# A change to a kernel

A Trainium2 kernel in raw Bass. Each change is traced through the code before it is run; then its result is given, and at the end why.

## The inputs

From the reference program:

~~~python
D_MODEL = 1024
BATCH = 1
SEQ = 256
DEPTH = 2
CHUNK = 64
D_CONV = 1024
CONV_GROUPS = 16
CONV_WIDTH = 3
D_SSM = 512
SSM_GROUP = 16
N_SSM_GROUPS = D_SSM // SSM_GROUP
SSM_STATE = 64
N_BRANCH = 2
PROJ_WIDTH = 3 * D_CONV + D_SSM + N_BRANCH * D_MODEL
D_FF = 7 * D_MODEL // 2
N_EXPERTS = 8
TOP_K = 2
N_DENSE = (DEPTH + 1) // 2
N_MOE = DEPTH // 2
RMS_EPS = 1e-6
DT_MIN = 1e-3
DT_MAX = 1e-1
kernel_name = "hybrid_conv_s5_moe_encoder"
_drawn_inputs = setup_inputs
def setup_inputs(seed: int = 0) -> dict:
    key = jax.random.key(seed)
    ks = jax.random.split(key, 32)
    f32 = jnp.float32
    nrm = lambda k, shape, scale: jax.random.normal(k, shape, f32) * scale
    n_idx = jnp.arange(SSM_STATE, dtype=f32)
    ssm_a_re = -0.5 + nrm(ks[5], (DEPTH, N_SSM_GROUPS, SSM_STATE), 0.01)
    ssm_a_im = math.pi * n_idx + nrm(ks[6], (DEPTH, N_SSM_GROUPS, SSM_STATE), 0.01)
    ssm_log_dt = jax.random.uniform(ks[7], (DEPTH, N_SSM_GROUPS), f32,
                                    math.log(DT_MIN), math.log(DT_MAX))
    return {
        "x": nrm(ks[0], (BATCH, SEQ, D_MODEL), 1.0),
        "norm_mix": 1.0 + nrm(ks[1], (DEPTH, D_MODEL), 0.02),
        "w_in": nrm(ks[2], (DEPTH, D_MODEL, PROJ_WIDTH), D_MODEL ** -0.5),
        "b_in": nrm(ks[3], (DEPTH, PROJ_WIDTH), 0.02),
        "conv_w": nrm(ks[4], (DEPTH, CONV_WIDTH, D_CONV), CONV_WIDTH ** -0.5),
        "w_conv_out": nrm(ks[8], (DEPTH, D_CONV, D_MODEL), D_CONV ** -0.5),
        "ssm_a_re": ssm_a_re,
        "ssm_a_im": ssm_a_im,
        "ssm_log_dt": ssm_log_dt,
        "ssm_b_re": nrm(ks[9], (DEPTH, N_SSM_GROUPS, SSM_STATE, SSM_GROUP), (2 * SSM_GROUP) ** -0.5),
        "ssm_b_im": nrm(ks[10], (DEPTH, N_SSM_GROUPS, SSM_STATE, SSM_GROUP), (2 * SSM_GROUP) ** -0.5),
        "ssm_c_re": nrm(ks[11], (DEPTH, N_SSM_GROUPS, SSM_GROUP, SSM_STATE), SSM_STATE ** -0.5),
        "ssm_c_im": nrm(ks[12], (DEPTH, N_SSM_GROUPS, SSM_GROUP, SSM_STATE), SSM_STATE ** -0.5),
        "ssm_d": nrm(ks[13], (DEPTH, D_SSM), 1.0),
        "w_glu": nrm(ks[14], (DEPTH, D_SSM, 2 * D_MODEL), D_SSM ** -0.5),
        "w_o": nrm(ks[15], (DEPTH, D_MODEL, D_MODEL), D_MODEL ** -0.5),
        "norm_ffn": 1.0 + nrm(ks[16], (DEPTH, D_MODEL), 0.02),
        "dense_w_gate": nrm(ks[17], (N_DENSE, D_MODEL, D_FF), D_MODEL ** -0.5),
        "dense_w_up": nrm(ks[18], (N_DENSE, D_MODEL, D_FF), D_MODEL ** -0.5),
        "dense_w_down": nrm(ks[19], (N_DENSE, D_FF, D_MODEL), D_FF ** -0.5),
        "router_w": nrm(ks[20], (N_MOE, D_MODEL, N_EXPERTS), D_MODEL ** -0.5),
        "router_b": nrm(ks[21], (N_MOE, N_EXPERTS), 0.01),
        "moe_w_gate": nrm(ks[22], (N_MOE, N_EXPERTS, D_MODEL, D_FF), D_MODEL ** -0.5),
        "moe_w_up": nrm(ks[23], (N_MOE, N_EXPERTS, D_MODEL, D_FF), D_MODEL ** -0.5),
        "moe_w_down": nrm(ks[24], (N_MOE, N_EXPERTS, D_FF, D_MODEL), D_FF ** -0.5),
        "norm_final": 1.0 + nrm(ks[25], (D_MODEL,), 0.02),
    }
def setup_inputs(seed=0):
    import zlib
    import numpy as np
    out = dict(_drawn_inputs(seed))
    spreads = {}
    factors = {'ssm_a_re': 8.0, 'router_b': 3.848, 'norm_final': 2.802}
    for name, (base, spread) in spreads.items():
        noise = np.random.default_rng([zlib.crc32(name.encode()), seed]).standard_normal(out[name].shape)
        drawn = base * np.exp(spread * noise) if base else spread * noise
        out[name] = __import__('jax').numpy.asarray(drawn.astype(out[name].dtype))
    for name, factor in factors.items():
        out[name] = (out[name] * factor).astype(out[name].dtype)
    return out
~~~

## The kernel

This version passes the check below. Parts that the changes do not touch are left out, as marked.

~~~python
import concourse.bass as bass
from concourse import mybir
from contextlib import ExitStack
def hybrid_encoder_kernel(
    nc, x, norm_mix, w_in, b_in, conv_w, w_conv_out, ssm_a_re, ssm_a_im, ssm_log_dt,
    ssm_b_re, ssm_b_im, ssm_c_re, ssm_c_im, ssm_d, w_glu, w_o, norm_ffn,
    dense_w_gate, dense_w_up, dense_w_down, router_w, router_b,
    moe_w_gate, moe_w_up, moe_w_down, norm_final, out,
):
    F32, F32R, I32, U32 = mybir.dt.float32, mybir.dt.float32r, mybir.dt.int32, mybir.dt.uint32
    ALU, ACT, AX = mybir.AluOpType, mybir.ActivationFunctionType, mybir.AxisListType
    P = 128
    T = x.shape[1]
    D = x.shape[2]
    L = w_in.shape[0]
    KC = D // P
    TH = T // P
    F = dense_w_gate.shape[2]
    E = moe_w_gate.shape[1]
    NS = ssm_a_re.shape[2]
    G = ssm_a_re.shape[1]
    CG = ssm_b_re.shape[3]
    DS = G * CG
    NST = G * NS // P
    NU = DS // P
# ... lines 26 to 30 left out
    PV_ROWS = 120
    PV_DT = PV_ROWS
    PV_N = PV_ROWS + NST
# ... lines 34 to 36 left out
    INDEX = [KINDS[:s].count(k) for s, k in enumerate(KINDS)]
    AT = {(k, i): s for s, (k, i) in enumerate(zip(KINDS, INDEX))}
# ... lines 39 to 44 left out
    RAW, SPL = 6, 3
    BC_AT = [3, 2]
    BU_AT = [3 + 2 * q for q in range(8)]
    Y_AT = [7 + 2 * q for q in range(8)]
# ... lines 49 to 55 stand in the diff
    with ctx:
        def sb(name, shape, dt=F32):
            return ctx.enter_context(nc.sbuf_tensor(name, shape, dt))
        def sem(name):
# ... lines 60 to 63 left out
        FR = sb("fr", [P, 4 * 2048], F32R)
# ... lines 65 to 69 left out
        def v3(ap, a):
            return ap.rearrange("p (a n) -> p a n", a=a)
        hH, hL = v3(FR[:, 0:2048], KC), v3(FR[:, 2048:4096], KC)
        pH, pL = v3(FR[:, 4096:6144], KC), v3(FR[:, 6144:8192], KC)
        yH, yL = v3(FR[:, 0:1024], NU), v3(FR[:, 2048:3072], NU)
        fH, fL = v3(FR[:, 4096:5120], 4), v3(FR[:, 6144:7168], 4)
        xgH, xgL = v3(FR[:, 0:1024], KC), v3(FR[:, 1024:2048], KC)
        tH, tL = v3(FR[:, 2048:2560], 4), v3(FR[:, 2560:3072], 4)
        zeroR = FR[:, 3072:3200]
        xT = v3(take(2048), KC)
# ... lines 80 to 85 left out
        tmpD = take(512)
        tmpP = take(512)
        ytmp = take(768)
        BTr, BTi, CTr, CTi = (v3(take(512), NU) for _ in range(4))
        cT = v3(regC, KC)
        hf = cT
# ... lines 92 to 98 left out
        braw = [v3(regS[:, 256 * i:256 * i + 256], NST) for i in range(2)]
        craw = [v3(regS[:, 512 + 256 * i:768 + 256 * i], NU) for i in range(2)]
# ... lines 101 to 111 left out
        ident = sb("ident", [P, P])
        tri = sb("tri", [P, P])
        onesM = sb("ones", [P, P])
        iota = sb("iota", [P, P])
        par = sb("par", [P, 2])
        pid = sb("pid", [P, 1], I32)
        KL = L * NST
# ... lines 119 to 123 left out
        rw = sb("rw", [P, KC, E])
        nst = sb("nst", [P, 16])
        moe = sb("moe", [P, 64 + 16 * 8])
        rkI = v3(sb("rki", [P, 2 * 12])[:, :], 2)
        gI = v3(sb("gi", [P, 2 * 12])[:, :], 2)
        meta = sb("meta", [P, 4], I32)
        gcur = sb("gcur", [P, 2])
        gslot = sb("gslot", [P, 1])
        zb = sb("zb", [P, 12])
        ps = ctx.enter_context(nc.psum_tensor("ps", [P, 8, 512], F32))
        raw_full = [sem(f"raw_full{i}") for i in range(RAW)]
        hi_ready, lo_ready, unit_used = sem("hi_ready"), sem("lo_ready"), sem("unit_used")
        x_in, par_in, bc_in, out_done = sem("x_in"), sem("par_in"), sem("bc_in"), sem("out_done")
        late_in, zero_ready = sem("late_in"), sem("zero_ready")
        phase_ready, sq_sum, v_half = sem("phase_ready"), sem("sq_sum"), sem("v_half")
        consts = sem("consts")
        pool_chain, dve_chain, act_chain = sem("pool_chain"), sem("dve_chain"), sem("act_chain")
        ldt_ready = sem("ldt_ready")
        xt_ps, pv_ps, pv_ready, x_copied = sem("xt_ps"), sem("pv_ps"), sem("pv_ready"), sem("x_copied")
        bprep, cprep, bt_ps, ct_ps, bct_ready = (
            sem(n) for n in ("bprep", "cprep", "bt_ps", "ct_ps", "bct_ready"))
        sq_ready, stat_ps, diag_ready, bc_ps, hf_ready, hh_ready, hl_ready = (
            sem(n) for n in ("sq_ready", "stat_ps", "diag_ready", "bc_ps", "hf_ready", "hh_ready", "hl_ready"))
# ... lines 147 to 155 left out
        r_logit, r_diff, r_tanh, r_sel, r_rank, r_meta, ht_ps, ht_ready, xa_ps, acc_init = (
            sem(n) for n in ("r_logit", "r_diff", "r_tanh", "r_sel", "r_rank", "r_meta", "ht_ps",
                             "ht_ready", "xa_ps", "acc_init"))
        e_sel, e_pt_ps, e_pt, e_xg_ps, e_xgh, e_xgl = (
            sem(n) for n in ("e_sel", "e_pt_ps", "e_pt", "e_xg_ps", "e_xgh", "e_xgl"))
# ... lines 161 to 172 left out
        def split_hi(act, n0, rounds=None):
            slot, n = n0 % RAW, half_unit(n0, rounds)
            fills = 16 * (n0 // RAW + 1)
            act.wait_ge(raw_full[slot], fills if rounds is None else rounds * 16 + fills)
            if n0 >= SPL:
                act.wait_ge(unit_used, n - (SPL - 1))
            act.activation(whi[:, slot % SPL, :], raw[:, slot, :], ACT.Copy).then_inc(hi_ready, 1)
# ... lines 180 to 190 left out
        vst = v3(regU[:, 0:256], 2)
        def parameter_rows(eng, l):
            rows = [(PV_B, b_in[l], 44), (PV_NM, norm_mix[l], KC), (PV_NF, norm_ffn[l], KC), (PV_D, ssm_d[l], NU)]
            eng.dma_start(ytmp[0:NST, 2 * l:2 * l + 2], ssm_log_dt[l].rearrange("(r g) -> r g", g=2)).then_inc(par_in, 16)
# ... lines 195 to 197 left out
            for r0, src, k in rows:
                eng.dma_start(vst[r0:r0 + k, l, :], src.rearrange("(r p) -> r p", p=P)).then_inc(par_in, 16)
# ... lines 200 to 203 left out
        def _(sp):
# ... lines 205 to 255 left out
            sp.wait_ge(r_meta, 1)
# ... lines 257 to 261 left out
            for j in range(2):
                slot = (MOE0 + j) % RAW
                sp.wait_ge(lo_ready, n_over * ITEM + (MOE0 + E * ITEM + j - (RAW - 1)))
# ... lines 265 to 268 left out
            sp.wait_ge(out_done, 16 * TH)
        @block.gpsimd
        def _(pool):
            n_chain = [0]
            def link(ins):
                n_chain[0] += 1
                ins.then_inc(pool_chain, 1)
                pool.wait_ge(pool_chain, n_chain[0])
            def mark(ins):
                n_chain[0] += 1
                ins.then_inc(pool_chain, 1)
            pool.dma_start(xin, x[0].rearrange("(h p) d -> p h d", p=P)).then_inc(x_in, 16)
            link(pool.memset(ident[:, :], 0.0))
            pool.affine_select(out=ident[:, :], in_=ident[:, :], compare_op=ALU.not_equal, fill=1.0,
                               base=0, pattern=[[-1, P]], channel_multiplier=1).then_inc(consts, 1)
            pool.memset(onesM[:, :], 1.0).then_inc(consts, 1)
            link(pool.memset(tri[:, :], 1.0))
            pool.affine_select(out=tri[:, :], in_=tri[:, :], compare_op=ALU.is_gt, fill=0.0,
                               base=0, pattern=[[1, P]], channel_multiplier=-1).then_inc(consts, 1)
            pool.iota(iota[:, :], pattern=[[1, P]], base=0, channel_multiplier=0,
                      allow_small_or_imprecise_dtypes=True).then_inc(consts, 1)
            pool.iota(pid[:, :], pattern=[[0, 1]], base=0, channel_multiplier=1).then_inc(consts, 1)
# ... lines 291 to 303 left out
            def double(l, k, m0, m1):
                w = 1 << k
                m = min(m1 - m0, 256 // w)
                for t0 in range(m0, m1, m):
                    ts = slice(t0, t0 + m)
                    er = pwr[:, k, l * NST + t0:l * NST + t0 + m].unsqueeze(2).to_broadcast([P, m, w])
                    ei = pwi[:, k, l * NST + t0:l * NST + t0 + m].unsqueeze(2).to_broadcast([P, m, w])
# ... lines 311 to 314 left out
                    mark(pool.tensor_tensor(s1, c0, ei, ALU.mult))
                    mark(pool.tensor_tensor(ta, s0, ei, ALU.mult))
                    link(pool.tensor_tensor(tb, s0, er, ALU.mult))
# ... lines 318 to 333 stand in the diff
                    pool.wait_ge(rot_done, 8 * l)
                link(pool.memset(cosT[:, :, 0:1], 1.0))
                link(pool.memset(sinT[:, :, 0:1], 0.0))
                NH = NST // 2
                for k in range(7):
                    if k > 0:
                        power(l, k)
                    if k < 4:
                        double(l, k, 0, NST)
# ... lines 343 to 345 left out
                pool.nop().then_inc(tab_ready, 1)
                rest = [[(4, NH, NST)], [(5, NH, NST)], [(6, NH, NH + 4)], [(6, NH + 4, NST)]]
                double(l, *rest[0][0])
                if l:
                    for (piece,) in rest[1:]:
                        double(l, *piece)
                    pool.nop().then_inc(tab_ready, 1)
                    norm_sums(2 * l)
                for q in range(8):
# ... lines 355 to 373 left out
                    if l == 0 and q < 3:
                        double(l, *rest[q + 1][0])
                        if q == 2:
                            pool.nop().then_inc(tab_ready, 1)
                if l + 1 < L:
                    pool.wait_ge(y_ps, 8 * (l + 1))
                    for i, (w, c) in enumerate(((ssm_b_re, ssm_c_re), (ssm_b_im, ssm_c_im))):
                        pool.dma_start(braw[i], w[l + 1].rearrange("(m g) n c -> (g n) m c", g=2)).then_inc(late_in, 16)
                        pool.dma_start(craw[i], c[l + 1].rearrange("(j g) c n -> (g c) j n", j=NU)).then_inc(late_in, 16)
                if l + 1 == L:
                    pool.wait_ge(y_ps, 8 * L)
                    pool.dma_start(gfin, norm_final.rearrange("(a n) -> a n", a=1).to_broadcast([P, D])).then_inc(late_in, 16)
# ... lines 386 to 393 left out
                norm_sums(2 * l + 1)
            pool.wait_ge(yl_ready, L)
            pool.memset(zeroR.bitcast(F32), 0.0).then_inc(zero_ready, 1)
        @block.scalar
        def _(act):
            n_chain = [0]
            def link(ins):
                n_chain[0] += 1
# ... lines 402 to 412 stand in the diff
                        act.wait_ge(x_copied, i + 1)
                    elif v == 2:
                        act.wait_ge(f_out, i + 1)
                    else:
                        wait_for(act, psum_free(v // 2, AT["w", i]))
                    act.activation(cT[:, 2 * i:2 * i + 2, :], xT[:, 2 * i:2 * i + 2, :], ACT.Square).then_inc(sq_ready, 1)
            def norm_hi(v):
                for i in range(4):
                    act.wait_ge(hf_ready, 4 * v + i + 1)
                    act.activation(hH[:, 2 * i:2 * i + 2, :], hf[:, 2 * i:2 * i + 2, :], ACT.Copy).then_inc(hh_ready, 1)
            def mixer(l):
                base = BASE[l]
                g0 = l * 10
                def early(s):
# ... lines 427 to 430 left out
                    if kind == "G":
# ... lines 432 to 434 left out
                        ins = act.activation(zg, ps[:, b0:b0 + 2, :].rearrange("p a n -> p (a n)"), ACT.Tanh, scale=0.5)
                        ins.then_inc(free_act, 1)
                        wait_for(act, psum_free(l, s))
                        act.activation(zg, zg, ACT.Copy, scale=0.5, bias=0.5).then_inc(gate_ready, 1)
# ... lines 439 to 456 left out
                    if kind in ("gc", "gs"):
                        wait_for(act, psum_free(l, s))
                        dst = (cT if kind == "gc" else gsT)[:, 2 * i:2 * i + 2, :]
                        act.activation(dst, dst, ACT.Copy, scale=0.5, bias=0.5).then_inc(gate_ready, 1)
                def late(s):
                    kind, i = KINDS[s], INDEX[s]
                    if kind == "b":
                        wait_for(act, psum_free(l, s))
                        act.activation(pH[:, 2 * i:2 * i + 2, :], gsT[:, 2 * i:2 * i + 2, :], ACT.Copy).then_inc(ph_ready, 1)
                    if kind == "V":
                        for j in range(2):
                            act.wait_ge(m_ready, 4 * l + 2 * i + j + 1)
                            t = 4 * i + 2 * j
                            act.activation(pH[:, t:t + 2, :], gsT[:, t:t + 2, :], ACT.Copy).then_inc(mh_ready, 1)
                for s in range(NSTEP + 1):
# ... lines 472 to 475 left out
                    if s < NSTEP:
                        split_hi(act, base + s + 2)
                    if s > 0 and s != AT["w", 0]:
                        late(s - 1)
                    if s in GELU_AT:
                        gi = GELU_AT.index(s)
                        act.wait_ge(gin_ready, 2 * l + gi + 1)
                        link(act.activation(ytmp[:, 0:512], ytmp[:, 0:512], ACT.Tanh, scale=0.7978845608028654))
                        act.activation(ytmp[:, 0:512], ytmp[:, 0:512], ACT.Copy, scale=0.5, bias=0.5).then_inc(gact_ready, 1)
                    if s == YSPLIT_AT:
                        act.wait_ge(gelu_done, 2 * (l + 1))
                        act.wait_ge(unit_used, base + AT["gs", 3] + 1)
                        act.activation(yH, uT, ACT.Copy).then_inc(yh_ready, 1)
# ... lines 489 to 497 stand in the diff
            norm_hi(1)
            n0 = NSTEP
            def f_tanh_step(blk, i, n):
                act.wait_ge(unit_used, n + 1)
                act.activation(tgF[:, i, :], ps[:, i, :], ACT.Tanh, scale=0.5).then_inc(f_tanh, 1)
            def f_hi_step(blk, i):
                act.wait_ge(f_hid, blk * 2 + (i + 1))
                act.activation(fH[:, 2 * i:2 * i + 2, :].rearrange("p a n -> p (a n)"), hbF[:, i, :], ACT.Copy).then_inc(f_hi, 1)
            def ffn_slot(blk, r, j):
# ... lines 507 to 509 left out
                split_hi(act, n0 + 4 + j + 2, r)
# ... lines 511 to 514 left out
            for j, (name, i) in enumerate(HEAD_STEPS):
                if j in (1, 2):
                    f_tanh_step(0, j - 1, n0 + j - 1)
                split_hi(act, n0 + j + 2)
# ... lines 519 to 523 left out
            for j in range(2):
                split_hi(act, n0 + ITEM + j)
                if j == 0:
                    f_hi_step(NB - 1, 1)
            norm_squares(2)
            norm_hi(2)
            mixer(1)
            norm_squares(3)
# ... lines 532 to 545 stand in the diff
                m = item * ITEM + MOE0
                def tanh_step(q, n):
                    act.wait_ge(unit_used, n)
                    act.activation(tgM, ps[:, 0, :], ACT.Tanh, scale=0.5).then_inc(e_tanh, 1)
                def thi_step(q):
                    act.wait_ge(e_t_ps, q + 1)
                    act.activation(FR[:, 2048:2560], ps[:, 2, :], ACT.Copy).then_inc(e_thi, 1)
                for j in range(4):
                    if j == 1:
                        act.wait_ge(e_pt_ps, item + 1)
                        act.activation(PT, ps[:, 7, 0:256], ACT.Copy).then_inc(e_pt, 1)
                        act.activation(gslot[:, :], ps[:, 7, 256:257], ACT.Copy).then_inc(e_pt, 1)
                    if j == 2:
                        tanh_step(item * NB, m + 2)
                    split_hi(act, MOE0 + j + 2, item * NB)
                with act.Fori(0, NB - 1) as r:
                    mm = m + r * 6
                    for j in range(6):
# ... lines 564 to 567 left out
                        split_hi(act, MOE0 + j + 6, item * NB + r)
                thi_step(item * NB + (NB - 1))
                act.wait_ge(e_xg_ps, item + 2)
                act.activation(FR[:, 0:1024], ps[:, 5:7, :].rearrange("p a n -> p (a n)"), ACT.Copy).then_inc(e_xgh, 1)
# ... lines 572 to 575 left out
                act.activation(ysc, ps[:, 3:5, :].rearrange("p a n -> p (a n)"), ACT.Copy,
                               scale=gslot[:, 0:1]).then_inc(e_y, 1)
            act.wait_ge(e_acc, n_over * 4 + 4 * E)
# ... lines 579 to 581 left out
        def _(dve):
            n_chain = [0]
            def link(ins):
                n_chain[0] += 1
                ins.then_inc(dve_chain, 1)
                dve.wait_ge(dve_chain, n_chain[0])
            def mark(ins):
                n_chain[0] += 1
                ins.then_inc(dve_chain, 1)
                return n_chain[0]
            def tt(o, a, b, op):
                return dve.tensor_tensor(o, a, b, op)
            def stt(o, a, s, b, op0, op1):
                return dve.scalar_tensor_tensor(out=o, in0=a, scalar=s, in1=b, op0=op0, op1=op1)
            def ts(o, a, s1, op0, s2=None, op1=None):
                if op1 is None:
                    return dve.tensor_scalar(o, a, s1, None, op0)
                return dve.tensor_scalar(o, a, s1, s2, op0, op1)
            MUL, ADD, SUB = ALU.mult, ALU.add, ALU.subtract
# ... lines 601 to 608 left out
            dve.wait_ge(consts, 5)
            dve.wait_ge(par_in, 16 * 8 * L)
            ldx = ytmp[0:NST, 64:64 + L * P].rearrange("p (l g n) -> p (l g) n", l=L, g=2)
            dve.tensor_copy(ldx, ytmp[0:NST, 0:2 * L].unsqueeze(2).to_broadcast([NST, 2 * L, P // 2])).then_inc(ldt_ready, 1)
            dve.wait_ge(pv_ps, 1)
# ... lines 614 to 623 left out
            sn, cs = p2[:, 0:KL], p2[:, KL:w2]
# ... lines 625 to 702 left out
            def prepare_bc(l):
# ... lines 704 to 706 left out
                if l == 0:
                    dve.wait_ge(bc_in, 16 * 6)
# ... lines 709 to 720 left out
                dve.nop().then_inc(bprep, 1)
# ... lines 722 to 728 left out
                dve.nop().then_inc(cprep, 1)
# ... lines 730 to 737 left out
            def norm(v):
                if v == 2:
                    for i in range(4):
                        dve.wait_ge(unit_used, BASE[1])
                        dve.tensor_copy(xT[:, 2 * i:2 * i + 2, :].rearrange("p a n -> p (a n)"), ps[:, 4 + i, :]).then_inc(f_out, 1)
# ... lines 743 to 748 left out
                dve.nop().then_inc(diag_ready, 1)
                dve.wait_ge(bc_ps, v + 1)
                pg = PV_NM if v % 2 == 0 else PV_NF
                def scaled(i):
                    for c in (2 * i, 2 * i + 1):
                        ins = stt(hf[:, c, :], xT[:, c, :], pv[:, v // 2, pg + c:pg + c + 1], ps[:, STAT_BANK[v], 256:512], MUL, MUL)
                    ins.then_inc(hf_ready, 1)
# ... lines 756 to 766 left out
            def rotate(l, q):
# ... lines 768 to 789 left out
                last = 0
                for a in range(2):
                    for z in (zr, zi):
                        o = z[:, buf, T * a:T * a + H]
                        last = mark(dve.tensor_tensor_scan(o, mg[a], o, 0.0, MUL, ADD))
                dve.wait_ge(dve_chain, last)
# ... lines 796 to 810 left out
            def gelu_in(l, gi):
# ... lines 812 to 817 left out
                dve.nop().then_inc(yd_done, 1)
# ... lines 819 to 823 left out
            def gelu_out(l, gi):
                y2 = uT[:, 2 * gi:2 * gi + 2, :].rearrange("p a n -> p (a n)")
                dve.wait_ge(gact_ready, 2 * l + gi + 1)
                tt(y2, y2, ytmp[:, 0:512], MUL).then_inc(gelu_done, 1)
            def mixer(l):
                base = BASE[l]
                def early(s):
                    kind, i = KINDS[s], INDEX[s]
                    b = bank_of(s)
                    if kind == "v":
# ... lines 834 to 844 left out
                        for w in range(3):
# ... lines 846 to 853 left out
                            dve.wait_ge(dve_chain, k)
# ... lines 855 to 883 left out
                    elif kind == "w":
                        dve.wait_ge(unit_used, base + s + 1)
                        xx = xT[:, 2 * i:2 * i + 2, :].rearrange("p a n -> p (a n)")
# ... lines 887 to 899 left out
                for s in range(NSTEP + 1):
                    if s > 0:
                        early(s - 1)
                    if s == BC_AT[l]:
                        finish_bc(l)
                    if s in GELU_AT:
                        gelu_in(l, GELU_AT.index(s))
                    if s == AT["w", 0]:
# ... lines 908 to 914 stand in the diff
                    if s > 0 and s != AT["w", 0]:
                        late(s - 1)
                    if s in BU_AT:
# ... lines 918 to 934 left out
            def f_silu_step(blk, i):
                dve.wait_ge(f_tanh, blk * 2 + (i + 1))
                stt(sgF[:, i, :], tgF[:, i, :], 1.0, ps[:, i, :], ADD, MUL).then_inc(f_silu, 1)
            def f_hid_step(blk, i, n):
                dve.wait_ge(unit_used, n + 1)
                dve.wait_ge(f_silu, blk * 2 + (i + 1))
                stt(hbF[:, i, :], sgF[:, i, :], 0.5, ps[:, 2 + i, :], MUL, MUL).then_inc(f_hid, 1)
# ... lines 942 to 976 left out
            mixer(1)
            norm(3)
            lg = v3(moe[:, 16:32], 2)
# ... lines 980 to 1032 stand in the diff
                dve.tensor_copy(gcur[:, :].unsqueeze(2), gI[:, :, item]).then_inc(e_sel, 1)
            def xg_lo(count):
                dve.wait_ge(e_xgh, count)
# ... lines 1036 to 1041 stand in the diff
                m = item * ITEM + MOE0
                def silu_step(q):
                    dve.wait_ge(e_tanh, q + 1)
                    stt(sgM, tgM, 1.0, ps[:, 0, :], ADD, MUL).then_inc(e_silu, 1)
                def hid_step(q, n):
                    dve.wait_ge(unit_used, n)
                    dve.wait_ge(e_silu, q + 1)
                    stt(hhM, sgM, 0.5, ps[:, 1, :], MUL, MUL).then_inc(e_hid, 1)
                def tlo_step(q):
                    dve.wait_ge(e_thi, q + 1)
                    tt(FR[:, 2560:3072], ps[:, 2, :], FR[:, 2048:2560].bitcast(F32), SUB).then_inc(e_tlo, 1)
# ... lines 1053 to 1074 left out
                dve.wait_ge(acc_init, 4)
                for k, bank in enumerate(COMB_BANKS):
# ... lines 1077 to 1079 left out
                    tt(a, a, ps[:, bank, :], ADD).then_inc(e_acc, 1)
            dve.wait_ge(fin_sq, TH)
            link(ts(nst[:, 8:10], nst[:, 0:2], 1.0 / D, MUL, RMS_EPS, ADD))
            inv_sqrt(nst[:, 2:4], nst[:, 8:10], nst[:, 4:6], nst[:, 6:8])
            dve.wait_ge(late_in, 16 * 5)
            for h in range(TH):
                stt(fin[:, h, :], acc[:, h, :], nst[:, 2 + h:3 + h], gfin, MUL, MUL).then_inc(fin_ready, 1)
# ... lines 1087 to 1098 stand in the diff
                    for h in range(TH):
# ... lines 1100 to 1105 stand in the diff
                return pe.matmul(o, w_l, x_h, start=False, stop=last, skip_group_check=True)
            def by_chunks(ready, bank, wh, wl, xh, xl):
                for k in range(KC):
                    if k % 2 == 0:
                        pe.wait_ge(ready[0], ready[1] + k // 2 + 1)
                    for j in range(2):
                        cols = slice(P * j, P * j + P)
                        ins = three(ps[:, bank, T * j:T * j + T], wh[:, k, cols], wl[:, k, cols], xh[:, k, :], xl[:, k, :],
# ... lines 1114 to 1124 stand in the diff
                ins.then_inc(stat_ps, 1)
                pe.wait_ge(diag_ready, v + 1)
                for h in range(TH):
                    ins = pe.matmul(ps[:, STAT_BANK[v], T + h * P:T + h * P + P], onesM[:, :], tmpD[:, h * P:h * P + P],
                                    start=True, stop=True)
                ins.then_inc(bc_ps, 1)
            def prepare_bc(l):
# ... lines 1132 to 1134 left out
                for i in range(2):
                    for j in range(NU):
                        ins = pe.transpose(ps[:, 4 + i, P * j:P * j + P], bd[i][:, P * j:P * j + P], ident[:, :])
                ins.then_inc(bt_ps, 1)
                pe.wait_ge(cprep, l + 1)
                pe.wait_ge(hf_ready, 8 * l + 4)
                for i in range(2):
                    for j in range(NU):
                        ins = pe.transpose(ps[:, 6 + i, P * j:P * j + P], cx[i][:, P * j:P * j + P], ident[:, :])
# ... lines 1144 to 1205 left out
            def up_or_gate(n, slot, bank, first_use=False):
                wh, wl = v3(whi[:, slot % SPL, :], 8), v3(wlo[:, slot % SPL, :], 8)
                pe.wait_ge(lo_ready, n + 1)
                if first_use:
                    by_chunks((hl_ready, 4), bank, wh, wl, hH, hL).then_inc(unit_used, 1)
# ... lines 1211 to 1227 left out
            for j, (name, i) in enumerate(HEAD_STEPS):
                n = n0 + j
                up_or_gate(n, n % RAW, j, first_use=(j == 0))
            pe.wait_ge(hf_ready, 8)
            for i in range(4):
                pe.matmul(ps[:, 4 + i, :], ident[:, :], xT[:, 2 * i:2 * i + 2, :], start=True, stop=False, skip_group_check=True)
            with pe.Fori(0, NB - 1) as r:
                for j, (name, i) in enumerate(LOOP_STEPS):
# ... lines 1236 to 1240 left out
                    elif name == "u":
# ... lines 1242 to 1244 left out
                        down(n, slot, r, i)
            for i in range(2):
                down(n0 + ITEM - 2 + i, (n0 + ITEM - 2 + i) % RAW, NB - 1, i, last=(i == 1))
            norm(2)
# ... lines 1249 to 1260 stand in the diff
                for c in range(KC):
                    ins = pe.transpose(ps[:, 2 * h + c // 4, P * (c % 4):P * (c % 4) + P], hf[:, c, h * P:h * P + P], ident[:, :])
                    if c % 4 == 3:
                        ins.then_inc(ht_ps, 1)
            pe.wait_ge(r_sel, 1)
            sel = v3(moe[:, 96:112], 2)
            pe.matmul(ps[:, 7, 32:40], tri[:, :], sel[:, 0, :], start=True, stop=True)
            pe.matmul(ps[:, 7, 40:48], onesM[:, :], sel[:, 0, :], start=True, stop=False)
# ... lines 1269 to 1281 stand in the diff
                for c in range(KC):
                    for h in range(TH):
# ... lines 1284 to 1292 stand in the diff
                wh, wl = v3(whi[:, slot % SPL, :], 4), v3(wlo[:, slot % SPL, :], 4)
                pe.wait_ge(lo_ready, n + 1)
                for k in range(4):
                    o, c = ps[:, bank, :], 4 * i + k
                    pe.matmul(o, xgH[:, c, :], wh[:, k, :], start=(c == 0), stop=False, skip_group_check=True)
                    pe.matmul(o, xgH[:, c, :], wl[:, k, :], start=False, stop=False, skip_group_check=True)
                    ins = pe.matmul(o, xgL[:, c, :], wh[:, k, :], start=False, stop=(c == KC - 1), skip_group_check=True)
                ins.then_inc(unit_used, 1)
            def expert_down(n, slot, q, i, last=False):
# ... lines 1302 to 1304 left out
                for k in range(2):
                    for j in range(2):
                        o, c, cols = ps[:, 3 + j, :], 2 * i + k, slice(512 * j, 512 * j + 512)
                        pe.matmul(o, tH[:, c, :], wh[:, k, cols], start=False, stop=False, skip_group_check=True)
                        pe.matmul(o, tH[:, c, :], wl[:, k, cols], start=False, stop=False, skip_group_check=True)
                        ins = pe.matmul(o, tL[:, c, :], wh[:, k, cols], start=False, stop=last and c == 3, skip_group_check=True)
                ins.then_inc(unit_used, 1)
            def turn_hidden(q):
                pe.wait_ge(e_hid, q + 1)
                for c in range(4):
                    ins = pe.transpose(ps[:, 2, P * c:P * c + P], hhM[:, P * c:P * c + P], ident[:, :])
                ins.then_inc(e_t_ps, 1)
            with pe.Fori(0, n_over + E) as item:
                m = item * ITEM + MOE0
                q0 = item * NB
                pe.wait_ge(e_xgl, item + 1)
                for j, (name, i) in enumerate(HEAD_STEPS):
                    if j == 0:
# ... lines 1323 to 1328 stand in the diff
                        for h in range(TH):
                            pe.transpose(ps[:, 7, P * h:P * h + P], PM[:, h, :], ident[:, :])
                        pe.matmul(ps[:, 7, 256:257], PM[:, 0, :], gcur[:, 0:1], start=True, stop=False)
# ... lines 1332 to 1334 left out
                for j in range(2):
                    pe.matmul(ps[:, 3 + j, :], zeroR, xgH[:, 0:4, :], start=True, stop=False, skip_group_check=True)
                with pe.Fori(0, NB - 1) as r:
                    mm = m + r * 6
                    q = q0 + r
                    for j, (name, i) in enumerate(LOOP_STEPS):
# ... lines 1341 to 1384 left out
~~~

## The check

Each version is built for the chip and then run in the instruction-level simulator with its race detector on. The run must end, and the outputs must be finite and agree with the reference within bounds. A version can fail by a data race, a semaphore race, a deadlock, NaN or inf, wrong values, a read of memory that it has not written, or a refusal by the build. The simulator fills memory that was never written with NaN and refuses most reads of bytes that still belong to an earlier tile.

## Change 1, to the kernel above

~~~diff
--- before.py
+++ after.py
@@ -49,7 +49,9 @@
     GELU_AT = [14, 22]
     YSPLIT_AT = 24
     PAIR = [(q, q + 4) if q < 4 else (q + 4, q + 8) for q in range(8)]
+    XA_BANK = [4, 3, 2, 1]
     STAT_BANK = [7, 7, 3, 7]
+    SUMMED = [4, 6, 4, 6]
     def bank_of(s):
         return (s % 2) * 2 + (s // 2) % 2
     ctx = ExitStack()
@@ -318,16 +320,16 @@
                     mark(pool.tensor_tensor(c1, c1, ta, ALU.subtract))
                     link(pool.tensor_tensor(s1, s1, tb, ALU.add))
             def norm_sums(v):
-                for i in (1, 2):
+                for i in range(1, SUMMED[v] // 2):
                     pool.wait_ge(sq_ready, 4 * v + i + 1)
                     ins = pool.tensor_tensor(cT[:, 0:2, :], cT[:, 0:2, :], cT[:, 2 * i:2 * i + 2, :], ALU.add)
-                    if i == 1:
+                    if i < SUMMED[v] // 2 - 1:
                         link(ins)
                 ins.then_inc(sq_sum, 1)
+            norm_sums(0)
             for n in range(2):
                 pool.wait_ge(hi_ready, n + 1)
                 pool.tensor_tensor(wlo[:, n, :], raw[:, n, :], whi[:, n, :].bitcast(F32), ALU.subtract).then_inc(lo_ready, 1)
-            norm_sums(0)
             pool.wait_ge(phase_ready, 1)
             for l in range(L):
                 if l:
@@ -402,11 +404,8 @@
                 ins.then_inc(act_chain, 1)
                 act.wait_ge(act_chain, n_chain[0])
             parameter_rows(act, 0)
-            for i, (w, c) in enumerate(((ssm_b_re, ssm_c_re), (ssm_b_im, ssm_c_im))):
-                act.dma_start(braw[i], w[0].rearrange("(m g) n c -> (g n) m c", g=2)).then_inc(bc_in, 16)
-                act.dma_start(craw[i], c[0].rearrange("(j g) c n -> (g c) j n", j=NU)).then_inc(bc_in, 16)
-            act.dma_start(rw[:, :, :], router_w[0].rearrange("(k p) e -> p k e", p=P)).then_inc(bc_in, 16)
-            act.dma_start(moe[:, 0:E], router_b[0:1, :].to_broadcast([P, E])).then_inc(bc_in, 16)
+            act.wait_ge(consts, 5)
+            link(act.activation(gslot[:, :], ident[:, 0:1], ACT.Copy))
             def norm_squares(v):
                 for i in range(4):
                     if v == 0:
@@ -489,9 +488,14 @@
             for i in range(4):
                 act.wait_ge(xt_ps, i + 1)
                 act.activation(xT[:, 2 * i:2 * i + 2, :].rearrange("p a n -> p (a n)"), ps[:, i, :], ACT.Copy).then_inc(x_copied, 1)
-                if i < 2:
-                    split_hi(act, i)
             norm_squares(0)
+            split_hi(act, 0)
+            split_hi(act, 1)
+            for i, (w, c) in enumerate(((ssm_b_re, ssm_c_re), (ssm_b_im, ssm_c_im))):
+                act.dma_start(braw[i], w[0].rearrange("(m g) n c -> (g n) m c", g=2)).then_inc(bc_in, 16)
+                act.dma_start(craw[i], c[0].rearrange("(j g) c n -> (g c) j n", j=NU)).then_inc(bc_in, 16)
+            act.dma_start(rw[:, :, :], router_w[0].rearrange("(k p) e -> p k e", p=P)).then_inc(bc_in, 16)
+            act.dma_start(moe[:, 0:E], router_b[0:1, :].to_broadcast([P, E])).then_inc(bc_in, 16)
             norm_hi(0)
             mixer(0)
             norm_squares(1)
@@ -532,14 +536,15 @@
             for b in range(4):
                 act.wait_ge(ht_ps, b + 1)
                 act.activation(htok[:, b // 2, 512 * (b % 2):512 * (b % 2) + 512], ps[:, b, :], ACT.Copy).then_inc(ht_ready, 1)
-            act.wait_ge(r_diff, 1)
-            act.activation(moe[:, 8:10], moe[:, 10:12], ACT.Tanh, scale=0.5).then_inc(r_tanh, 1)
+                if b == 1:
+                    act.wait_ge(r_diff, 1)
+                    act.activation(moe[:, 8:10], moe[:, 10:12], ACT.Tanh, scale=0.5).then_inc(r_tanh, 1)
+            act.wait_ge(e_xg_ps, 1)
+            act.activation(FR[:, 0:1024], ps[:, 5:7, :].rearrange("p a n -> p (a n)"), ACT.Copy).then_inc(e_xgh, 1)
             for b in range(4):
                 act.wait_ge(xa_ps, b + 1)
-                bank = (4, 5, 0, 1)[b]
+                bank = XA_BANK[b]
                 act.activation(acc[:, b // 2, 512 * (b % 2):512 * (b % 2) + 512], ps[:, bank, :], ACT.Copy).then_inc(acc_init, 1)
-            act.wait_ge(e_xg_ps, 1)
-            act.activation(FR[:, 0:1024], ps[:, 5:7, :].rearrange("p a n -> p (a n)"), ACT.Copy).then_inc(e_xgh, 1)
             act.wait_ge(r_meta, 1)
             n_over = act.value_load(meta[0:1, 0:1], min_val=0, max_val=3)
             with act.Fori(0, n_over + E) as item:
@@ -908,7 +913,7 @@
                         late(s - 1)
                     if s < NSTEP:
                         split_lo(dve, base + s + 2)
-                    if s == BC_AT[l] - 2:
+                    if s == 0:
                         if l == 0:
                             prepare_bc(0)
                         link(dve.memset(ucv[:, :, 0:2], 0.0))
@@ -980,53 +985,38 @@
             mx = v3(moe[:, 32:48], 2)
             ix = v3(moe[:, 48:64], 2)
             oh0, oh1 = v3(moe[:, 64:80], 2), v3(moe[:, 80:96], 2)
-            sel, gt = v3(moe[:, 96:112], 2), v3(moe[:, 112:128], 2)
+            sel = v3(moe[:, 96:112], 2)
+            gt = gI[:, :, 0:E]
             rk = v3(moe[:, 128:144], 2)
-            t16, t16b = v3(moe[:, 144:160], 2), v3(moe[:, 160:176], 2)
+            t16 = v3(moe[:, 144:160], 2)
             over, cs = moe[:, 176:184], moe[:, 184:192]
+            mark(dve.memset(rkI[:, :, E:12], -1.0))
+            mark(dve.memset(gI[:, :, E:12], 0.0))
             dve.wait_ge(r_logit, 1)
-            for h in range(2):
-                link(tt(lg[:, h, :], ps[:, 7, 8 * h:8 * h + 8], moe[:, 0:E], ADD))
-                link(dve.max(mx[:, h, :], lg[:, h, :]))
-                link(dve.max_index(ix[:, h, :].bitcast(U32), mx[:, h, :], lg[:, h, :]))
+            link(tt(lg, v3(ps[:, 6, 0:16], 2), moe[:, 0:E].unsqueeze(1).to_broadcast([P, 2, E]), ADD))
+            mark(dve.max(mx[:, 0, :], lg[:, 0, :]))
+            link(dve.max(mx[:, 1, :], lg[:, 1, :]))
             tt(moe[:, 10:12], mx[:, :, 0], mx[:, :, 1], SUB).then_inc(r_diff, 1)
+            mark(dve.max_index(ix[:, 0, :].bitcast(U32), mx[:, 0, :], lg[:, 0, :]))
+            link(dve.max_index(ix[:, 1, :].bitcast(U32), mx[:, 1, :], lg[:, 1, :]))
             link(dve.tensor_copy(t16, ix.bitcast(U32)))
             for h in range(2):
-                link(ts(oh0[:, h, :], iota[:, 0:E], t16[:, h, 0:1], ALU.is_equal))
-                link(ts(oh1[:, h, :], iota[:, 0:E], t16[:, h, 1:2], ALU.is_equal))
+                mark(ts(oh0[:, h, :], iota[:, 0:E], t16[:, h, 0:1], ALU.is_equal))
+                ins = ts(oh1[:, h, :], iota[:, 0:E], t16[:, h, 1:2], ALU.is_equal)
+                last = mark(ins)
+            dve.wait_ge(dve_chain, last)
             tt(sel, oh0, oh1, ADD).then_inc(r_sel, 1)
             dve.wait_ge(r_tanh, 1)
-            link(ts(moe[:, 12:14], moe[:, 8:10], 0.5, MUL, 0.5, ADD))
+            mark(ts(moe[:, 12:14], moe[:, 8:10], 0.5, MUL, 0.5, ADD))
             link(ts(moe[:, 14:16], moe[:, 8:10], -0.5, MUL, 0.5, ADD))
-            for h in range(2):
-                link(ts(gt[:, h, :], oh0[:, h, :], moe[:, 12 + h:13 + h], MUL))
-                link(stt(gt[:, h, :], oh1[:, h, :], moe[:, 14 + h:15 + h], gt[:, h, :], MUL, ADD))
+            mark(ts(gt[:, 0, :], oh0[:, 0, :], moe[:, 12:13], MUL))
+            link(ts(gt[:, 1, :], oh0[:, 1, :], moe[:, 13:14], MUL))
+            mark(stt(gt[:, 0, :], oh1[:, 0, :], moe[:, 14:15], gt[:, 0, :], MUL, ADD))
+            link(stt(gt[:, 1, :], oh1[:, 1, :], moe[:, 15:16], gt[:, 1, :], MUL, ADD))
             dve.wait_ge(r_rank, 1)
             dve.wait_ge(r_sel, 1)
             link(stt(rk, v3(ps[:, 7, 32:48], 2), 1.0, sel, ADD, MUL))
-            link(ts(rk, rk, -1.0, ADD))
-            link(dve.tensor_copy(rkI[:, :, 0:E], rk))
-            link(dve.tensor_copy(gI[:, :, 0:E], gt))
-            link(dve.memset(rkI[:, :, E:12], -1.0))
-            link(dve.memset(gI[:, :, E:12], 0.0))
-            link(ts(over, ps[:, 7, 64:72], float(P), ALU.is_gt))
-            link(dve.tensor_tensor_scan(cs, onesM[:, 0:E], over, 0.0, MUL, ADD))
-            link(dve.tensor_copy(meta[:, 0:1], cs[:, E - 1:E]))
-            link(ts(rk, rk, -float(P - 1), ADD))
-            for j in range(3):
-                mj = moe[:, 144:152]
-                link(ts(mj, cs, float(j + 1), ALU.is_equal))
-                link(tt(mj, mj, over, MUL))
-                link(tt(moe[:, 152:160], mj, iota[:, 0:E], MUL))
-                link(dve.reduce_sum(moe[:, 160:161], moe[:, 152:160], axis=AX.X))
-                link(dve.tensor_copy(meta[:, 1 + j:2 + j], moe[:, 160:161]))
-                for h in range(2):
-                    link(tt(moe[:, 152:160], mj, rk[:, h, :], MUL))
-                    link(dve.reduce_sum(moe[:, 160:161], moe[:, 152:160], axis=AX.X))
-                    link(ts(rkI[:, h, E + j:E + j + 1], moe[:, 160:161], -1.0, ADD))
-                    link(tt(moe[:, 152:160], mj, gt[:, h, :], MUL))
-                    link(dve.reduce_sum(gI[:, h, E + j:E + j + 1], moe[:, 152:160], axis=AX.X))
-            dve.nop().then_inc(r_meta, 1)
+            link(ts(rkI[:, :, 0:E], rk, -1.0, ADD))
             def select_tokens(item):
                 for h in range(2):
                     dve.tensor_scalar(PM[:, h, :], iota[:, :], rkI[:, h, item], None, ALU.is_equal).then_inc(e_sel, 1)
@@ -1036,6 +1026,26 @@
                 tt(FR[:, 1024:2048], ps[:, 5:7, :].rearrange("p a n -> p (a n)"), FR[:, 0:1024].bitcast(F32),
                    SUB).then_inc(e_xgl, 1)
             select_tokens(slice(0, 1))
+            mj, ids = v3(tmpD[:, 0:24], 3), v3(tmpD[:, 24:48], 3)
+            prod, idf = tmpD[:, 48:96].rearrange("p (h j e) -> p h j e", h=2, j=3), tmpD[:, 96:99]
+            mj4 = mj.unsqueeze(1).to_broadcast([P, 2, 3, E])
+            mark(ts(rk, rk, -float(P), ADD))
+            link(ts(over, ps[:, 7, 64:72], float(P), ALU.is_gt))
+            link(dve.tensor_tensor_scan(cs, onesM[:, 0:E], over, 0.0, MUL, ADD))
+            mark(dve.tensor_copy(meta[:, 0:1], cs[:, E - 1:E]))
+            for j in range(3):
+                last = mark(ts(mj[:, j, :], cs, float(j + 1), ALU.is_equal))
+            dve.wait_ge(dve_chain, last)
+            link(tt(mj, mj, over.unsqueeze(1).to_broadcast([P, 3, E]), MUL))
+            mark(tt(ids, mj, iota[:, 0:E].unsqueeze(1).to_broadcast([P, 3, E]), MUL))
+            link(tt(prod, mj4, rk.unsqueeze(2).to_broadcast([P, 2, 3, E]), MUL))
+            mark(dve.reduce_sum(idf, ids, axis=AX.X))
+            link(dve.reduce_sum(rkI[:, :, E:E + 3], prod, axis=AX.X))
+            mark(dve.tensor_copy(meta[:, 1:4], idf))
+            mark(ts(rkI[:, :, E:E + 3], rkI[:, :, E:E + 3], -1.0, ADD))
+            link(tt(prod, mj4, gt.unsqueeze(2).to_broadcast([P, 2, 3, E]), MUL))
+            link(dve.reduce_sum(gI[:, :, E:E + 3], prod, axis=AX.X))
+            dve.nop().then_inc(r_meta, 1)
             xg_lo(1)
             n_over = dve.value_load(meta[0:1, 0:1], min_val=0, max_val=3)
             with dve.Fori(0, n_over + E) as item:
@@ -1087,12 +1097,6 @@
         @block.tensor
         def _(pe):
             pe.wait_ge(consts, 5)
-            pe.wait_ge(ldt_ready, 1)
-            for l in range(L):
-                pe.transpose(ps[:, 6, l * PV_N:l * PV_N + PV_ROWS], vst[0:PV_ROWS, l, :], ident[0:PV_ROWS, 0:PV_ROWS])
-                ins = pe.transpose(ps[:, 6, l * PV_N + PV_DT:l * PV_N + PV_N], ytmp[0:NST, 64 + l * P:64 + l * P + P],
-                                   ident[0:NST, 0:NST])
-            ins.then_inc(pv_ps, 1)
             pe.wait_ge(x_in, 16)
             for i in range(4):
                 for c in (2 * i, 2 * i + 1):
@@ -1100,6 +1104,12 @@
                         o = (c % 2) * T + h * P
                         ins = pe.transpose(ps[:, i, o:o + P], xin[:, h, c * P:c * P + P], ident[:, :])
                 ins.then_inc(xt_ps, 1)
+            pe.wait_ge(ldt_ready, 1)
+            for l in range(L):
+                pe.transpose(ps[:, 6, l * PV_N:l * PV_N + PV_ROWS], vst[0:PV_ROWS, l, :], ident[0:PV_ROWS, 0:PV_ROWS])
+                ins = pe.transpose(ps[:, 6, l * PV_N + PV_DT:l * PV_N + PV_N], ytmp[0:NST, 64 + l * P:64 + l * P + P],
+                                   ident[0:NST, 0:NST])
+            ins.then_inc(pv_ps, 1)
             def three(o, w_h, w_l, x_h, x_l, first, last):
                 pe.matmul(o, w_h, x_h, start=first, stop=False, skip_group_check=True)
                 pe.matmul(o, w_h, x_l, start=False, stop=False, skip_group_check=True)
@@ -1114,11 +1124,11 @@
                                     k == 0 and j == 0, k == KC - 1)
                 return ins
             def norm(v):
-                for c in (0, 1, KC - 2, KC - 1):
+                for c in [0, 1] + list(range(SUMMED[v], KC)):
                     if c == 0:
                         pe.wait_ge(sq_sum, v + 1)
-                    if c == KC - 2:
-                        pe.wait_ge(sq_ready, 4 * v + 4)
+                    elif c % 2 == 0:
+                        pe.wait_ge(sq_ready, 4 * v + c // 2 + 1)
                     for h in range(TH):
                         ins = pe.matmul(ps[:, STAT_BANK[v], h:h + 1], cT[:, c, h * P:h * P + P], onesM[:, 0:1],
                                         start=(c == 0 and h == 0), stop=(c == KC - 1), skip_group_check=True)
@@ -1249,12 +1259,13 @@
             pe.wait_ge(f_out, 4)
             mixer(1)
             norm(3)
-            pe.wait_ge(hf_ready, 16)
             pe.wait_ge(bc_in, 16 * 6)
-            for h in range(TH):
-                for c in range(KC):
-                    ins = pe.matmul(ps[:, 7, E * h:E * h + E], hf[:, c, h * P:h * P + P], rw[:, c, :],
-                                    start=(c == 0), stop=(c == KC - 1))
+            for c in range(KC):
+                if c % 2 == 0:
+                    pe.wait_ge(hf_ready, 12 + c // 2 + 1)
+                for h in range(TH):
+                    ins = pe.matmul(ps[:, 6, E * h:E * h + E], hf[:, c, h * P:h * P + P], rw[:, c, :],
+                                    start=(c == 0 and h == 0), stop=(c == KC - 1), skip_group_check=True)
             ins.then_inc(r_logit, 1)
             wait_for(pe, psum_free(1, NSTEP - 1))
             for h in range(TH):
@@ -1269,13 +1280,10 @@
             pe.matmul(ps[:, 7, 40:48], tri[:, :], sel[:, 1, :], start=False, stop=True)
             pe.matmul(ps[:, 7, 64:72], onesM[:, :], sel[:, 0, :], start=True, stop=False)
             pe.matmul(ps[:, 7, 64:72], onesM[:, :], sel[:, 1, :], start=False, stop=True).then_inc(r_rank, 1)
-            for b in range(4):
+            def turn_residual(b):
                 h = b // 2
-                bank = (4, 5, 0, 1)[b]
-                if b == 2:
-                    pe.wait_ge(ht_ready, 2)
                 for c in range(4 * (b % 2), 4 * (b % 2) + 4):
-                    ins = pe.transpose(ps[:, bank, P * (c % 4):P * (c % 4) + P], xT[:, c, h * P:h * P + P], ident[:, :])
+                    ins = pe.transpose(ps[:, XA_BANK[b], P * (c % 4):P * (c % 4) + P], xT[:, c, h * P:h * P + P], ident[:, :])
                 ins.then_inc(xa_ps, 1)
             def gather(count):
                 pe.wait_ge(e_sel, count * 3)
@@ -1284,9 +1292,11 @@
                         ins = pe.matmul(ps[:, 5 + c // 4, P * (c % 4):P * (c % 4) + P], htok[:, h, c * P:c * P + P],
                                         PM[:, h, :], start=(h == 0), stop=(h == TH - 1))
                 ins.then_inc(e_xg_ps, 1)
+            turn_residual(0)
             pe.wait_ge(ht_ready, 4)
-            pe.wait_ge(acc_init, 4)
             gather(1)
+            for b in range(1, 4):
+                turn_residual(b)
             pe.wait_ge(r_meta, 1)
             n_over = pe.value_load(meta[0:1, 0:1], min_val=0, max_val=3)
             def expert_product(n, slot, bank, i):
@@ -1323,6 +1333,7 @@
                         pe.wait_ge(e_silu, q0)
                     if j == 2:
                         pe.wait_ge(e_hid, q0)
+                        pe.wait_ge(acc_init, 4)
                     expert_product(m + j, (MOE0 + j) % RAW, 0 if name == "g" else 1, i)
                     if j == 0:
                         pe.wait_ge(e_acc, item * 4)
~~~

### Trace

1. Hunks in order.
   - Constants `XA_BANK = [4, 3, 2, 1]` and `SUMMED = [4, 6, 4, 6]`.
   - Pool `norm_sums`: the pair count follows `SUMMED`; the v=0 call moves ahead of the two `wlo` subtractions (`cT`, `sq_sum`, `lo_ready`).
   - ACT prologue: six `bc_in` DMAs move later; a `consts` wait and a Copy into `gslot` are added.
   - ACT start: `norm_squares(0)` runs before `split_hi` 0 and 1; the DMAs follow.
   - ACT router: tanh after the second `htok` copy; `FR[:, 0:1024]` copy before the `acc` copies.
   - DVE mixer: `prepare_bc(0)` and the `ucv` memset at `s == 0`.
   - DVE router: logits from bank 6, links thinned to marks, overflow work after `select_tokens`, scratch in `tmpD`.
   - PE: pv transposes after x transposes; `norm` columns; logits in bank 6 by chunk; `turn_residual`; `acc_init` wait moved into the expert loop.

2. Norm sums. With `SUMMED[v]` = 4, `range(1, 2)` gives i=1 only: it waits `sq_ready` 4v+2, adds pair 1 to pair 0, has no link, and its one increment is `sq_sum`. With 6, i=1 is linked and i=2 carries `sq_sum`. PE takes columns 0, 1, 4, 5, 6, 7 for 4, and 0, 1, 6, 7 for 6. All eight chunks are counted once. Waits: c=0 on `sq_sum`; c=4 on 4v+3; c=6 on 4v+4. The direct columns are never written by Pool. The stat bank is opened by c=0, h=0; h=1 then writes column 1 with clear bits, so it overwrites first. This closes.

3. Could the moved `norm_sums(0)` block Pool? It needs `sq_ready` 2, which needs `x_copied` and hence `xt_ps`. PE's x transposes need only `consts` and `x_in`, both produced by Pool earlier. ACT reaches `norm_squares(0)` after four copies and then does `split_hi(act, 0)` and `(act, 1)`; Pool waits `hi_ready` 1 and 2 after that. No arrow returns to Pool. The pv transposes follow x and need `ldt_ready`, which DVE posts after `consts` and `par_in`; `parameter_rows(act, 0)` still precedes ACT's new wait. Banks 0-3 and 6 are separate. No cycle.

4. ACT warm-up: `consts` receives five increments (ident, onesM, tri, iota, pid), so 5 means all are done. It reads `ident[:, 0:1]` after that and is linked. `gslot` is rewritten only in the expert loop. The late DMAs total six at 16, matching `bc_in` 96 in DVE `prepare_bc` and in PE. Could anything touch `braw` or `craw` between the old and new issue points? A writer there would already have spoiled the data under the early DMA, which stays live until `prepare_bc(0)`.

5. `prepare_bc(0)` moves from s=1 (`BC_AT[0]` is 3) to s=0; layer 1 already had its memset at 0. Its only printed wait is `bc_in` 96, whose DMAs are issued before `norm_hi(0)`. Thus DVE at s=0 does not wait on a later ACT step. `finish_bc` stays at s=3. PE's C transposes into banks 6 and 7 still wait `hf_ready` 4. The bodies at 704-728 and the placement of `bd`, `cx` and `ucv` are left out, so aliasing with s=0 readers is not decided here.

6. Router logits. Does PE now write while DVE reads the scale row? `scaled` reads `ps[:, STAT_BANK[3], 256:512]`, bank 7; logits go to bank 6. This matters because the Trainium skill (PSUM page) says a TensorE write and a VectorE read of one bank and quadrant collide. Chunk waits are 13, 14, 15, 16, so `hf` pairs are present and the later `hf` transposes are covered. `start` only at c=0, h=0: the same page says this clears bits for the whole bank. A second start at h=1 would break group 0 now that the groups interleave; here columns 8:16 find clear bits and overwrite. `r_logit` sits on the last matmul. Earlier bank-6 use in mixer 1 is ahead of the residual, squares and norm(3) dependency. It closes on the printed dependencies.

7. DVE chain. `link` waits for the total of all marks, so a mark followed by a link completes both.
   - `lg` is linked; both maxes finish before `r_diff`.
   - Both `max_index` calls finish before `t16`.
   - Four one-hots finish at `last` before `sel`.
   - The two gate coefficient vectors finish before the products; both products finish before the two `stt` updates, the second of which is linked.
   - The tail memsets touch columns 8:12, distinct from `gt` = columns 0:8, and finish by the first link.

   The Vector page warns that a same-engine read-after-write without a semaphore is stale; every printed pair here has one.

8. Values: `rk` = (rank+1)*sel; `rkI[:, :, 0:E]` = rk-1. Previously the overflow source was (rk-1)-127; now it is rk-128, equal. The summed overflow entry then gets -1 as before. Empty entries give 0-1 = -1, matching no token. Column 11 remains -1.

9. Overflow block. `mj` is tmpD 0:24, `ids` 24:48, `prod` 48:96, `idf` 96:99: disjoint. `mj` is written per j and waited, then multiplied by `over`. `ids` and `prod` finish before the two reductions; those finish before `meta` and the in-place subtraction; `prod` is rewritten only after its reduction. The final link precedes the `r_meta` nop, which matters since a bare nop is no completion signal. `prod` has three free dims, 2x3x8, and the Trainium skill (DVE operand page) names a form with three 3-D patterns for tensor-tensor work. The fp32 reductions leave [2,3] and [3]. Was `tmpD` still being read by PE for the norm broadcast? DVE waited `bc_ps` in `norm(3)`, after those matmuls. Whether `PM` shares `tmpD` is left out.

10. DVE reads `ps[:, 7, 64:72]` after releasing PE through `e_sel`. PE meanwhile writes banks 5, 6, then 3, 2, 1. Its next bank-7 write is in the expert loop, behind `pe.wait_ge(r_meta, 1)`. ACT reads `ps[:, 5:7, :]`, banks 5 and 6 only. No collision.

11. Residual and gather. b=0 goes to bank 4 before `ht_ready` 4; b=1, 2, 3 use banks 3, 2, 1 after it, so ACT has emptied the hidden copies. ACT uses the same `XA_BANK[b]` and the same `acc` quarter. ACT order is `htok` 0, 1, tanh, `htok` 2, 3, gather copy, four `acc` copies. The tanh needs `r_diff`, which needs `r_logit`, issued before the `hf` transposes; PE needs no ACT action for those. `e_sel` needs `r_tanh` and `r_rank`; both arrive. Then `e_xg_ps` frees ACT, and `xa_ps` 2 to 4 come from PE afterward. No cycle.

12. With the old `acc_init` wait removed before `gather(1)`, who guards banks 1-4? The ACT `tanh_step` after two units reads bank 0, so the head starts with two gate products in bank 0; that bank was released by `ht_ready` 4. At j=2 the line `pe.wait_ge(acc_init, 4)` precedes the first bank-1 product. Zeroing banks 3 and 4 and `turn_hidden` into bank 2 come after the head. DVE's accumulation also waits `acc_init` 4. Later items pass the wait at once.

13. No printed line yields a fault. The riskiest new access is the product into bank 1 while ACT may still be copying the residual, closed by the j=2 `acc_init` wait. Residual doubt lies in hidden aliases of `tmpD` and of the earlier `prepare_bc` writes. The forecast is a pass.

Verdict before the run: it passes the check (chance of passing: 80 in 100).

### Result

The version passed the check.

## Why change 1 passed

A near version failed with a data race:

~~~text
PsumBankConflict: PSUM bank conflict (core 0): PE WRITE(ps) and the earlier DVE READ(ps) both use PSUM bank 7, partitions 0-31, and nothing orders them: the earlier instruction is DVE instruction #854 and engine PE is only synchronized with DVE instructions through #848.
[cut]
~~~

From that version to this one:

~~~diff
--- before.py
+++ after.py
@@ -994,5 +994,5 @@
             mark(dve.memset(gI[:, :, E:12], 0.0))
             dve.wait_ge(r_logit, 1)
-            link(tt(lg, v3(ps[:, 7, 0:16], 2), moe[:, 0:E].unsqueeze(1).to_broadcast([P, 2, E]), ADD))
+            link(tt(lg, v3(ps[:, 6, 0:16], 2), moe[:, 0:E].unsqueeze(1).to_broadcast([P, 2, E]), ADD))
             mark(dve.max(mx[:, 0, :], lg[:, 0, :]))
             link(dve.max(mx[:, 1, :], lg[:, 1, :]))
@@ -1265,5 +1265,5 @@
                     pe.wait_ge(hf_ready, 12 + c // 2 + 1)
                 for h in range(TH):
-                    ins = pe.matmul(ps[:, 7, E * h:E * h + E], hf[:, c, h * P:h * P + P], rw[:, c, :],
+                    ins = pe.matmul(ps[:, 6, E * h:E * h + E], hf[:, c, h * P:h * P + P], rw[:, c, :],
                                     start=(c == 0 and h == 0), stop=(c == KC - 1), skip_group_check=True)
             ins.then_inc(r_logit, 1)
~~~

The easiest place to break is the chunked router logits. DVE's `scaled` reads `ps[:, STAT_BANK[v], 256:512]` for every `hf` column, and `STAT_BANK[3]` is 7. PE now starts after `pe.wait_ge(hf_ready, 12 + c // 2 + 1)`, that is `hf_ready` 13, when only columns 0 and 1 are finished and six bank-7 reads remain. The kernel before the change had `pe.wait_ge(hf_ready, 16)`, so its bank-7 logits came after all eight reads.

This version keeps the early start and puts the logits in `ps[:, 6, E * h:E * h + E]`; DVE reads `ps[:, 6, 0:16]`.

The near version differs only in using bank 7 in those two places. Its message reports a PE write and DVE read #854 in bank 7, with PE synchronized through #848. The gap of six likely is the reads for columns 2 to 7: the message does not name the lines, and part of `norm` is left out.

The deciding rule is in the message and on the PSUM page of the Trainium skill: two engines on one bank and quadrant need ordering, even at different columns. The logits and the scale row do use different columns.

On a chip. No chip run of this version is shown, and a pass in the simulator leaves that open.

The trace in hindsight. Step 6 decided it: it set the `scaled` reads of bank 7 against the early chunk waits 13 to 16 and closed the collision with bank 6, the near version's one difference. Step 5 left aliases of `bd`, `cx` and `ucv` open, and step 9 left `PM` against `tmpD` open; the pass settles both for the simulator only. Step 6 on earlier bank-6 use, step 11 on the `hf` transposes (`psum_free` is not printed) and step 12 on the order of `HEAD_STEPS` rest on left-out lines.

To carry over. When a consumer on PE is changed to start per chunk, check whether the producer on DVE still reads the consumer's PSUM bank for later chunks, even at other columns; the old full wait may have been what ordered them.
